# A change to a kernel

A Trainium2 kernel in raw Bass. Each change is traced through the code before it is run; then its result is given, and at the end why.

## The inputs

From the reference program:

~~~python
D_MODEL = 2048
BATCH = 1
SEQ = 512
DEPTH = 1
D_MIX = D_MODEL
WIDTH_A = D_MIX // 2
WIDTH_B = D_MIX - WIDTH_A
CHUNK = 128
HEADS_A = 8
DH_A = WIDTH_A // HEADS_A
HEADS_B = 16
DH_B = WIDTH_B // HEADS_B
Q_BLOCK = 128
EPS = 1e-6
SPLIT_SIZES = (WIDTH_A, WIDTH_A, WIDTH_A, WIDTH_B, WIDTH_B, WIDTH_B, WIDTH_B, HEADS_B)
D_IN = sum(SPLIT_SIZES)
DEPTH_2 = 2
GRID_W = 64
CTX_LEN = 256
GLA_HEADS = 4
GLA_DK = 256
GLA_DV = 256
GLA_KEY_W = GLA_HEADS * GLA_DK
GLA_VAL_W = GLA_HEADS * GLA_DV
GLA_GATE_RANK = 16
GLA_TAU = 16.0
GLA_CHUNK = 64
CONV_W = D_MODEL // 2
CONV_K = 3
POOL_W = D_MODEL
POOL_WINDOWS = (2, 4, 8, 16)
POOL_GROUP = POOL_W // len(POOL_WINDOWS)
E_SIZES = (GLA_KEY_W, GLA_VAL_W, GLA_GATE_RANK, GLA_GATE_RANK, GLA_KEY_W, GLA_VAL_W,
           CONV_W, CONV_W, CONV_W, CONV_W)
E_IN = sum(E_SIZES)
E_STATE_COLS = GLA_KEY_W + GLA_VAL_W + 2 * GLA_GATE_RANK
E_MIX = GLA_VAL_W + CONV_W
O_IN = 2 * POOL_W
LN_EPS = 1e-5
_drawn_inputs = setup_inputs
def setup_inputs(seed=0):
    out = dict(first_inputs(seed))
    for name, value in second_inputs(seed + 1).items():
        if name != "x":
            out[name + "_2"] = value
    return out
def setup_inputs(seed=0):
    import zlib
    import numpy as np
    out = dict(_drawn_inputs(seed))
    spreads = {}
    factors = {'b_ada': 4.917,
     'ln_v_b': 8.0,
     'ctx_2': 8.0,
     'c_ctx_2': 8.0,
     'b_ada_2': 6.424,
     'w_gate_f_2': 8.0,
     'b_gate_f_2': 8.0,
     'w_gate_b_2': 8.0,
     'b_gate_b_2': 8.0,
     'gla_norm_w_2': 47.913,
     'pool_scale_2': 46.305}
    for name, (base, spread) in spreads.items():
        noise = np.random.default_rng([zlib.crc32(name.encode()), seed]).standard_normal(out[name].shape)
        drawn = base * np.exp(spread * noise) if base else spread * noise
        out[name] = jnp.asarray(drawn.astype(out[name].dtype))
    for name, factor in factors.items():
        out[name] = (out[name] * factor).astype(out[name].dtype)
    return out
~~~

## The kernel

This version passes the check below. Parts that the changes do not touch are left out, as marked.

~~~python
import numpy as np
import concourse.bass as bass
from concourse import mybir
P = 128
D = 2048
S = 512
SC = 256
KT = D // P
GC = 512
NT = S // P
NTC = SC // P
EPS, LN_EPS = 1e-6, 1e-5
ALPHA = float(np.float32(4.0 ** 0.25))
TAU = 16.0
HEADS_A, HEADS_B, DH_B = 8, 16, 64
GLA_HEADS, DK = 4, 256
GRID_R, GRID_W = 8, 64
# ... lines 18 to 22 left out
def plan():
    g = []
    def add(name, w, col, n, mode, operand, kt=KT, tile0=0, tok=S, width=GC):
# ... lines 26 to 57 left out
    kc = 0
# ... lines 59 to 63 left out
    hosts = [("f", 0), ("q", 0), ("q", 1), ("k", 0), ("k", 1), ("v", 0), ("v", 1), ("gb", 0), ("gb", 1),
# ... lines 65 to 71 left out
GROUPS, FIRST, CHUNKS = plan()
DVE_EVAC = ("wo1", "wo2", "wo3", "xp", "pool")
N_START = 8
VEC = {}
# ... lines 76 to 86 left out
assert KT in [T_HEAD + sum(T_LEVEL[:n + 1]) for n in range(len(LEVELS))]
# ... lines 88 to 125 left out
TMP = 0
AT_X_TOK, AT_START, AT_WS_RAW = 0, 8192, 16384
AT_RSTD_X, AT_PARK = 6144, 6656
START_RING, SLABS, SLAB = 6, 4, 4
AT_VA, AT_K, AT_V, AT_WST, AT_BS, AT_F, AT_FQ = 2048, 6144, 10240, 14336, 15360, 16384, 16896
AT_NEGF, AT_LOGIT, AT_PT, AT_OTOK, AT_STAGE = 2048, 3072, 4096, 5120, 14336
ST_Q, ST_HIGH, ST_LOW = 0, 1, 2
# ... lines 133 to 138 left out
AT_RT, AT_WG, AT_VE, AT_ST, AT_VH, AT_G, AT_E, AT_M, AT_AM, AT_R, AT_QB = (
    2048, 2560, 3072, 7168, 8192, 9216, 10240, 11264, 13312, 15360, 15872)
AT_CONV, CONV_SLOTS = 3072, 7
AT_ROWS, AT_GATE = 2048, 4352
AT_OUT = 8704
ARENA = 17408
class Build:
# ... lines 146 to 157 left out
        self.acc = sb("acc", [P, 2, 2, GC])
# ... lines 159 to 164 left out
        self.small = sb("small", [P, 96])
# ... lines 166 to 168 left out
        self.stage = [nc.alloc_sbuf_tensor_at("stage_even", [P, 3, S], f32r, offset=acc_at),
                      nc.alloc_sbuf_tensor_at("stage_odd", [P, 3, S], f32r, offset=arena_at + 4 * AT_STAGE)]
        self.ps = nc.alloc_psum_tensor("ps", [P, 8, GC], f32)
# ... lines 172 to 187 left out
    def at(self, word, *shape):
        n = 1
        for k in shape:
            n *= k
        assert word + n <= ARENA, (word, shape)
        v = self.arena[:, word:word + n]
        if len(shape) == 2:
            v = v.rearrange("p (a b) -> p a b", a=shape[0])
        if len(shape) == 3:
            v = v.rearrange("p (a b c) -> p a b c", a=shape[0], b=shape[1])
        return v
    def sem(self, name):
        if name not in self.sems:
            self.sems[name] = self.nc.alloc_semaphore(name)
        return self.sems[name]
    def weight(self, g):
        name, _, part = g["w"].partition(".")
        w = self.A[name]
        w = w[0, int(part)] if part else w[0]
# ... lines 207 to 211 left out
    return (0, 1, 2, 3) if slab < SLABS - 1 else (0, 2, 1, 3)
def slab_input(B, slab):
    return B.at(TMP if slab % 2 else AT_VA, SLAB, S)
def ordinal(n):
# ... lines 216 to 221 stand in the diff
def sync_program(B, sp):
    A, sem, at = B.A, B.sem, B.at
    sp.dma_start(B.const[:, :], A["const"]).then_inc(sem("const_in"), 16)
    sp.dma_start(at(AT_X_TOK, NT, D), A["x"][0].rearrange("(n p) d -> p n d", p=P)).then_inc(sem("x_in"), 16)
# ... lines 226 to 238 left out
    c = GROUPS[FIRST["f"]]["part"] * GC
# ... lines 240 to 267 left out
    def modulation(n, m):
        part, o = GROUPS[n]["part"], ordinal(n)
# ... lines 270 to 279 left out
    def stream(n, middle=None):
        pairs = GROUPS[n]["kt"] // 2
        before = n and GROUPS[n - 1]["part"] is not None
# ... lines 283 to 315 left out
    def attention_turn(r, k):
        g = GROUPS[attention_first(k)]
        def f_row(q, h):
            sp.wait_ge(sem("logits"), r * 16 + (32 * k + 8 * q + 4 * h + 4))
# ... lines 320 to 388 left out
    for n, name in enumerate(names):
# ... lines 390 to 404 left out
        if name == "f":
            sp.wait_ge(sem("op_tile"), KT)
            sp.wait_ge(sem("va_used"), 4 * SLABS)
            for r, v in enumerate(("ln_v_g", "ln_v_b")):
                sp.dma_start(at(TMP, 2, 1024)[:, r, :], A[v].to_broadcast([P, 1024])).then_inc(sem("ln_rows_in"), 16)
# ... lines 410 to 429 left out
def gate_weights(B, sp, dst, cols, signal):
    for d, (w, b) in enumerate((("w_gate_f_2", "b_gate_f_2"), ("w_gate_b_2", "b_gate_b_2"))):
# ... lines 432 to 435 left out
def head_rows(h):
    own, other = (slice(DH_B * (x % 2), DH_B * (x % 2 + 1)) for x in (h, h + 1))
    return own, other
def head_source(B, h):
    own, _ = head_rows(h)
    return B.Y[own, 8 + h // 2, :], B.at(AT_K, 8, S)[own, h // 2, :]
def pool_program(B, pool):
    nc, sem, at = B.nc, B.sem, B.at
    pool.wait_ge(sem("acc_step"), 6)
    for b in range(4 * SLABS):
        g, kt = va_block(b)
        if b >= RAW:
            pool.wait_ge(sem("va_used"), b - RAW + 1)
        pool.dma_start(B.w_raw[:, b % RAW, :, :],
# ... lines 450 to 455 stand in the diff
        q, k = head_source(B, h)
        if h == 0:
            pool.wait_ge(sem("part_summed"), o)
        elif h == 1:
# ... lines 460 to 463 left out
        nc.gpsimd.tensor_copy(stage[own, ST_Q, :], q)
        nc.gpsimd.tensor_copy(stage[own, ST_HIGH, :], k)
        nc.gpsimd.drain().then_inc(sem("stage_high"), 1)
        nc.gpsimd.tensor_tensor(stage[own, ST_LOW, :], k, stage[own, ST_HIGH, :].bitcast(mybir.dt.float32),
                                mybir.AluOpType.subtract)
# ... lines 469 to 475 left out
    nc.gpsimd.memset(B.small[0:1, 95:96], 0.0).then_inc(sem("gates_cleared"), 1)
# ... lines 477 to 481 left out
    nc.gpsimd.memset(B.small[0:1, 95:96], 0.0).then_inc(sem("gates_cleared"), 1)
def row_loads(B, act):
    A, sem = B.A, B.sem
# ... lines 485 to 511 left out
def scalar_program(B, act):
    nc, sem, at, ps, Y = B.nc, B.sem, B.at, B.ps, B.Y
    ACT = mybir.ActivationFunctionType
    f32 = mybir.dt.float32
    Act = nc.scalar.activation
    def high_tile(c, width):
# ... lines 518 to 520 left out
        if c >= RING:
            act.wait_ge(sem("w_used"), c - RING + 1)
        Act(B.w_hi[:, c % RING, 0:width], B.w_raw[:, raw, c % 2, 0:width], ACT.Copy).then_inc(sem("hi_done"), 1)
    def step(n, t):
        c, k, width = GROUPS[n]["kc"], GROUPS[n]["kt"], GROUPS[n]["width"]
        after = GROUPS[n + 1]["width"] if n + 1 < len(GROUPS) else 0
# ... lines 527 to 530 left out
    def ahead(n):
        c, k, width = GROUPS[n]["kc"], GROUPS[n]["kt"], GROUPS[n]["width"]
        after = GROUPS[n + 1]["width"] if n + 1 < len(GROUPS) else 0
        if k == KT and after == width and not early(n) and not split_behind(n, 0) \
                and GROUPS[n]["name"] not in ("wo1", "ck", "cv", "wo2", "wo3"):
            with act.Fori(0, 2) as r:
                for t in range(c + 4, c + 12):
# ... lines 538 to 540 left out
                    act.wait_ge(sem("w_used"), r * 8 + (t - RING + 1))
                    Act(B.w_hi[:, t % RING, 0:width], B.w_raw[:, raw, t % 2, 0:width],
                        ACT.Copy).then_inc(sem("hi_done"), 1)
# ... lines 544 to 552 left out
    def split_beside(n, t):
        g = GROUPS[n]
        for operand, k in split_behind(n, t):
            if g["name"] == "gb" and t in (0, 8):
                act.wait_ge(sem("tmp_free"), tmp_uses(n) + t // 8)
            if g["name"] == "egb" and t == 0:
                act.wait_ge(sem("tmp_free"), tmp_uses(n) + 1)
# ... lines 560 to 566 left out
    def high_operand(k):
        Act(B.op_hi[:, k, :], Y[:, k, :], ACT.Copy).then_inc(sem("op_high"), 1)
# ... lines 569 to 574 left out
    def conv_ahead(n):
        for t in range(KT):
            high_tile(GROUPS[n]["kc"] + 4 + t, GC)
            for j in range(8):
                if CONV_AT[j] == (GROUPS[n]["i"], t):
                    act.wait_ge(sem(f"conv_in_{j}"), 16)
                    x = at(AT_CONV, CONV_SLOTS, 4, S)[:, j % CONV_SLOTS, 3, :]
                    Act(x, x, ACT.Silu).then_inc(sem("conv_gate"), 1)
            split_beside(n, t)
    def split_hi(operand, src, tok=S, tiles=KT, ready=None):
        if operand:
            last = max(x["kc"] + x["kt"] for x in GROUPS if x["operand"] == operand - 1)
            act.wait_ge(sem("w_used"), last)
        for t in range(tiles):
            Act(B.op_hi[:, t, 0:tok], src(t), ACT.Copy).then_inc(sem("op_high"), 1)
            if 4 <= t < 4 + early(first_use(operand)):
                step(first_use(operand), t - 4)
    def context_operand(k):
        last_host = FIRST["wo1"] + (2 if k < 12 else 3)
        act.wait_ge(sem("part_taken"), ordinal(last_host))
# ... lines 595 to 597 left out
        act.wait_ge(sem("w_used"), GROUPS[FIRST["wo1"] + 3]["kc"] + k + 1)
        x = at(TMP, 4, S)[:, k % 4, 0:SC]
        Act(x, context_slot(ps, k), ACT.Identity, scale=B.mod[:, 160 + k:161 + k], bias=B.mod[:, 144 + k:145 + k])\
            .then_inc(sem("modulated"), 1)
        nc.scalar.drain()
        Act(B.op_hi[:, k, 0:SC], x, ACT.Copy).then_inc(sem("op_high"), 1)
# ... lines 604 to 608 left out
    def norm():
# ... lines 610 to 620 left out
        Act(r, r, ACT.Exp, scale=-0.5).then_inc(sem("deviation"), 1)
# ... lines 622 to 693 left out
        Act(r, r, ACT.Ln, bias=B.eps[:, 0:1])
        nc.scalar.drain()
        Act(r, r, ACT.Exp, scale=-0.5).then_inc(sem("deviation"), 1)
# ... lines 697 to 699 left out
    def normed_operand():
        n = first_use(5)
        act.wait_ge(sem("w_used"), GROUPS[n]["kc"])
        for t in range(KT):
# ... lines 704 to 709 left out
            Act(B.op_hi[:, t, :], x, ACT.Copy).then_inc(sem("op_high"), 1)
# ... lines 711 to 723 left out
    Act(B.vec[:, 0:48], B.vec[:, 0:48], ACT.Silu).then_inc(sem("vec_ready"), 1)
    for t in range(KT):
        act.wait_ge(sem("turned"), t + 1)
        Act(Y[:, t, :], ps[:, 1 + t % 4, :], ACT.Copy).then_inc(sem("x_turned"), 1)
    norm()
    for slab in range(SLABS):
        for t in range(SLAB):
            k = SLAB * slab + t
            act.wait_ge(sem("modulated"), k + 1)
            Act(B.op_hi[:, k, :], slab_input(B, slab)[:, t, :], ACT.Copy).then_inc(sem("op_high"), 1)
    for c in range(4):
        high_tile(c, GROUPS[FIRST["f"]]["width"])
    for n, g in enumerate(GROUPS):
# ... lines 737 to 746 left out
        if name == "va":
            va = at(AT_VA, NT, 1024)[:, :, i * GC:(i + 1) * GC]
            if i == 0:
                act.wait_ge(sem("va_used"), 4 * (SLABS - 1) + 2)
                Act(va, ps[:, 0:4, :], ACT.Gelu).then_inc(B.bank_free[0], 1)
            else:
# ... lines 753 to 755 left out
                Act(va[:, 3, :], at(AT_PARK, S), ACT.Gelu).then_inc(B.bank_free[1], 1)
# ... lines 757 to 761 left out
        bank = 4 * (n % 2)
        free = B.bank_free[n % 2]
        if name not in DVE_EVAC:
            act.wait_ge(sem("w_used"), g["kc"] + g["kt"])
        banks = ps[:, bank:bank + 4, :]
        if name == "f":
# ... lines 768 to 770 left out
            Act(f, ps[96:112, bank, :], ACT.Identity, bias=B.bf[96:112, :]).then_inc(free, 1)
# ... lines 772 to 776 left out
            Act(f2, f2, ACT.Ln, bias=1.0).then_inc(sem("f_log"), 1)
            act.wait_ge(sem("value_variance"), 1)
            Act(B.small[:, 0:4], B.small[:, 0:4], ACT.Sqrt).then_inc(sem("value_deviation"), 1)
        if name == "q":
            if i == 0:
                act.wait_ge(sem("spilled"), 16)
            Act(Y[:, 8 + 4 * i:12 + 4 * i, :], banks, ACT.Copy, scale=DH_B ** -0.5).then_inc(free, 1)
        if name == "k":
            Act(at(AT_K, 8, S)[:, 4 * i:4 * i + 4, :], banks, ACT.Copy).then_inc(free, 1)
        if name == "v":
            Act(at(AT_V, NT, 1024)[:, :, i * GC:(i + 1) * GC], banks, ACT.Copy).then_inc(free, 1)
# ... lines 788 to 791 left out
        if name in TMP_USERS:
            act.wait_ge(sem("tmp_free"), tmp_uses(n) + 1)
            Act(at(TMP, 4, S), banks, ACT.Silu).then_inc(sem("tmp_full"), 1)
# ... lines 795 to 800 left out
        if name == "cr":
            Act(B.arena[0:32, AT_RC:AT_RC + SC], ps[0:32, bank, 0:SC], ACT.Copy).then_inc(free, 1)
        if name == "ck":
            Act(at(AT_KC, NTC, 1024)[:, :, i * GC:(i + 1) * GC], ps[:, bank:bank + 2, :], ACT.Copy).then_inc(free, 1)
        if name == "cv":
            Act(at(AT_VC, NTC, 1024)[:, :, i * GC:(i + 1) * GC], ps[:, bank:bank + 2, :], ACT.Copy).then_inc(free, 1)
            if i == 1:
                from_mod(3)
        if name == "r":
            act.wait_ge(sem("gates_cleared"), 2)
            Act(B.arena[0:32, AT_RT:AT_RT + S], ps[0:32, bank, :], ACT.Copy).then_inc(free, 1)
        if name == "ek":
            act.wait_ge(sem("spilled"), 80)
            Act(Y[:, 4 * i:4 * i + 4, :], banks, ACT.Copy).then_inc(free, 1)
        if name == "eq":
            Act(Y[:, 8 + 4 * i:12 + 4 * i, :], banks, ACT.Copy, scale=DK ** -0.5).then_inc(free, 1)
        if name == "ev":
            Act(at(AT_VE, NT, 1024)[:, :, i * GC:(i + 1) * GC], banks, ACT.Copy).then_inc(free, 1)
        if name == "gt":
            Act(at(AT_GATE, KT, S)[:, 4 * i:4 * i + 4, :], banks, ACT.Silu).then_inc(free, 1)
# ... lines 821 to 851 left out
UNITS = NT * HEADS_B
def attention_scalar(B, act):
    nc, sem, at, ps, Y = B.nc, B.sem, B.at, B.ps, B.Y
    ACT = mybir.ActivationFunctionType
    Act = nc.scalar.activation
    logit, p_t = at(AT_LOGIT, 2, S), at(AT_PT, 2, S)
    kc = GROUPS[FIRST["ua"]]["kc"]
    act.sem_inc(sem("p_taken"), 1)
    act.sem_inc(sem("gate_left"), 4)
    made = 4
    def high_to(tiles):
        nonlocal made
        while made < tiles:
            c = kc + made
            if c % 2 == 0:
                act.wait_ge(B.w_in[c // 2 % RAW], 16 * (c // (2 * RAW) + 1))
# ... lines 868 to 879 stand in the diff
        else:
            act.wait_ge(sem("scores"), 4 * (h - 1) + 1)
        _, other = head_rows(h)
        _, k = head_source(B, h)
        Act(B.stage[h % 2][other, ST_HIGH, :], k, ACT.Copy).then_inc(sem("stage_other_high"), 1)
    stage_high(0)
# ... lines 886 to 912 stand in the diff
        nc.scalar.drain().then_inc(B.bank_free[n], 2)
def level_buffer(B, n):
    return B.at(TMP if n % 2 else AT_M, 4, S).rearrange("p (w a) s -> p w a s", w=2)
def gla_scalar(B, act):
    nc, sem, at, ps, Y = B.nc, B.sem, B.at, B.ps, B.Y
    ACT = mybir.ActivationFunctionType
    Act = nc.scalar.activation
    M, tmp, G, E = at(AT_M, 2, 2, S), at(TMP, 4, S), at(AT_G, 2, S), at(AT_E, 2, S)
    am = at(AT_AM, NT, S)
    tot = B.small[:, 0:16]
    first = FIRST["beside"]
    kc = GROUPS[first]["kc"]
# ... lines 925 to 927 left out
    act.wait_ge(sem("part_tile"), KT * ordinal(first))
    with act.Fori(0, GLA_HEADS) as i:
        made = 4
        def high_to(tiles):
            nonlocal made
            while made < tiles:
# ... lines 934 to 936 left out
                act.wait_ge(sem("w_used"), i * 32 + (c - RING + 1))
                Act(B.w_hi[:, c % RING, :], B.w_raw[:, c // 2 % RAW, c % 2, :], ACT.Copy).then_inc(sem("hi_done"), 1)
                made += 1
        def leave(k):
            act.wait_ge(sem("w_used"), i * 32 + (kc + KT * (k + 1)))
            act.wait_ge(sem("beside_stored"), i * 32 + 16 * (k + 1))
            out = B.a_raw[:, :, :, :].rearrange("p a b c -> p (a b) c")
            for b in range(4):
                Act(out[:, b, :], ps[:, b, :], ACT.Copy).then_inc(sem("beside_left"), 1)
# ... lines 946 to 949 left out
        Act(M[:, 1, :, :], Y[:, bass.ds(i * 2 + 8, 2), :], ACT.Copy).then_inc(sem("head_staged"), 1)
# ... lines 951 to 954 left out
        Act(tmp, tmp, ACT.Exp, scale=-1.0)
        high_to(6)
        nc.scalar.drain()
        for d in range(2):
            Act(tmp[:, 2 * d:2 * d + 2, :], tmp[:, 2 * d:2 * d + 2, :], ACT.Ln, bias=1.0).then_inc(sem("g_log"), 1)
        high_to(9)
        act.wait_ge(sem("totals"), i + 1)
        Act(B.small[:, 16:32], tot, ACT.Exp, scale=1.0 / TAU).then_inc(sem("block_decays"), 1)
        for n in range(len(LEVELS)):
            act.wait_ge(sem("distances"), i * len(LEVELS) + n + 1)
            x = level_buffer(B, n).rearrange("p w a s -> p (w a s)")
            Act(x, x, ACT.Exp, scale=1.0 / TAU).then_inc(sem("decays"), 1)
# ... lines 967 to 974 left out
        Act(tmp[:, 0:2, :], tmp[:, 0:2, :], ACT.Exp, scale=-1.0 / TAU)
        Act(tmp[:, 2:4, :], E, ACT.Exp, scale=1.0 / TAU).then_inc(sem("cross_decays"), 1)
        high_to(32)
        act.wait_ge(sem("cross_scores"), i + 1)
        for j in range(NT):
            if j:
                last = Act(am[:, j, 0:P * j], ps[:, 4 + j, 0:P * j], ACT.Copy)
            if j < NT - 1:
                last = Act(am[:, j, P * (j + 1):S], ps[:, 4 + j, P * (j + 1):S], ACT.Copy)
# ... lines 984 to 992 left out
        Act(at(AT_R, 1, S), at(AT_R, 1, S), ACT.Exp, scale=-0.5).then_inc(sem("o_deviation"), 1)
        high_to(36)
    nc.scalar.drain().then_inc(B.bank_free[(FIRST["egb"] - 1) % 2], GLA_HEADS + 1)
    nc.scalar.drain().then_inc(B.bank_free[FIRST["egb"] % 2], GLA_HEADS)
def tensor_program(B, pe):
    nc, sem, at, ps, Y = B.nc, B.sem, B.at, B.ps, B.Y
    f32 = mybir.dt.float32
# ... lines 1000 to 1007 stand in the diff
        return last
    def block_products(g, n, slot, t, low, taken=None):
        block, quarter = divmod(t, 4)
        if taken is not None:
            pe.wait_ge(sem("part_taken"), taken)
# ... lines 1013 to 1022 left out
    def tile_products(g, n, slot, t, low, taken=None, left=None):
        operand_low = KT * g["operand"] + g["tile0"] + t + 1
        bank = 4 * (n % 2)
# ... lines 1026 to 1028 left out
        if g["mode"] == "T":
            w, tok = g["width"], g["tok"]
            blocks = [(j, min(P, w - j * P)) for j in range((w + P - 1) // P)]
            for j, m in blocks:
# ... lines 1033 to 1036 left out
                if j == 3 and taken is not None:
                    pe.wait_ge(sem("part_taken"), taken)
# ... lines 1039 to 1047 left out
        else:
            for j in range(g["tok"] // P):
                if j == 3 and taken is not None:
                    pe.wait_ge(sem("part_taken"), taken)
# ... lines 1052 to 1060 left out
    def group(n, r=None):
# ... lines 1062 to 1065 left out
        elif n >= 2:
# ... lines 1067 to 1069 left out
        pending = n >= 2 and GROUPS[n - 2]["part"] is not None
        taken = c(ordinal(n - 1), 2) if pending else None
        hook = n >= 1 and GROUPS[n - 1]["part"] is not None
        if g["name"] in ("ek", "r") and n in (FIRST["ek"], FIRST["r"]):
            pe.wait_ge(sem("states_out"), 1 + (n == FIRST["r"]))
        for t in range(g["kt"]):
            pe.wait_ge(sem("hi_done"), c(g["kc"] + t + 1, 32))
            if by_blocks(g):
                pe.wait_ge(sem("op_tile"), KT * (g["operand"] + 1))
                block_products(g, n, (g["kc"] + t) % RING, t, g["kc"] + t + 1, taken if t == 12 else None)\
                    .then_inc(sem("w_used"), 1)
                last_sums(g["name"] == "wo3", t)
            else:
                pe.wait_ge(sem("op_high"), KT * g["operand"] + g["tile0"] + t + 1)
                tile_products(g, n, (g["kc"] + t) % RING, t, c(g["kc"] + t + 1, 32), taken if t == 0 else None)\
                    .then_inc(sem("w_used"), 1)
            if g["name"] in ("wo2", "wo3") and g["i"] == 1 and t == SHIFT_AT:
                pe.wait_ge(sem("shift_added"), ("wo2", "wo3").index(g["name"]) + 1)
# ... lines 1088 to 1099 stand in the diff
        if t == 11:
            pe.wait_ge(B.bank_free[(n - 1) % 2], (n - 1) // 2 + 1)
            pe.wait_ge(sem("squares_added"), 3 * k + 3)
            mm(ps[:, bank, :], B.ones, at(AT_SUM, S), start=True, stop=False)
            mm(ps[:, bank + 1, :], B.ones, at(AT_QSUM, S), start=True, stop=False)
        for b in {12: (0,), 13: (1,), 14: (2,), 15: (3,)}.get(t, ()):
            pe.wait_ge(sem("centred"), 7 * k + 4 + b)
            last = mm(ps[:, bank, :], B.ones, Y[:, 12 + b, :], start=False, stop=b == 3)
# ... lines 1108 to 1110 left out
            last = mm(ps[:, bank + 1, :], B.ones, at(AT_SQ, 4, S)[:, b, :], start=False, stop=b == 3)
# ... lines 1112 to 1120 left out
    def context_logits(d):
        if d == 0:
            pe.wait_ge(B.bank_free[FIRST["cr"] % 2], FIRST["cr"] // 2 + 1)
            pe.wait_ge(sem("part_taken"), ordinal(FIRST["cr"]))
# ... lines 1125 to 1147 left out
    def context_states(half):
# ... lines 1149 to 1152 left out
        else:
            pe.wait_ge(sem("ctx_keys"), 2)
            pe.wait_ge(sem("ctx_decays"), 2)
            pe.wait_ge(sem("part_taken"), ordinal(FIRST["cv"]))
# ... lines 1157 to 1206 left out
        last = turn(ps[:, 0, r * P:r * P + k], rows[0:k, r, :], k)
# ... lines 1208 to 1218 left out
        last = turn(ps[:, 5 + h // 4, h % 4 * P:(h % 4 + 1) * P], at(AT_WS_RAW, HEADS_A, P)[:, h, :])
    last.then_inc(sem("ws_turned"), 1)
    norm_squares()
    def reduce_slab(slab):
# ... lines 1223 to 1227 left out
        reduce_parts(slab % 2, ps[:, 7, :]).then_inc(sem("start_summed"), 1)
    def value_product(slab, b, k, j):
# ... lines 1230 to 1232 left out
        own = g == 1 and j == 3
# ... lines 1234 to 1262 left out
    mixer_tensor(B, pe, reduce_parts)
# ... lines 1264 to 1267 left out
    group(F["cr"])
# ... lines 1269 to 1271 left out
    group(F["r"])
    group(F["r"] + 1)
    run(F["eq"], 1)
    run(F["ev"], 1)
# ... lines 1276 to 1282 stand in the diff
    run(F["wo2"] + 2, 1)
    run(F["xp"], 1)
    run(F["xp"] + 2, 1)
    run(F["gt"], 1)
# ... lines 1287 to 1290 left out
    for j in range(4):
        pe.wait_ge(sem("scaled"), 4 * 2 + j + 1)
        for t in range(NT):
# ... lines 1294 to 1296 left out
            for q in range(4):
                last = turn(ps[:, OUT_BANK + k % 4, q * P:(q + 1) * P], Y[:, 4 * j + q, t * P:(t + 1) * P])
            last.then_inc(sem("out_turned"), 1)
def mixer_tensor(B, pe, reduce_parts):
    nc, sem, at, ps, Y = B.nc, B.sem, B.at, B.ps, B.Y
# ... lines 1302 to 1304 left out
    o = ordinal(FIRST["v"] + 2)
    pe.wait_ge(sem("part_taken"), o - 1)
    pe.wait_ge(sem("part_tile"), KT * o)
    reduce_parts((o - 1) % 2, ps[:, 7, :]).then_inc(sem("part_summed"), 1)
# ... lines 1309 to 1318 left out
    pe.sem_inc(sem("pv"), 2)
    pe.sem_inc(sem("p_turned"), 2)
    pe.sem_inc(sem("o_turned"), 2)
def attention_tensor(B, pe, tile_products):
    nc, sem, at, ps, Y = B.nc, B.sem, B.at, B.ps, B.Y
    mm = nc.tensor.matmul
    v = at(AT_V, NT, 1024)
    logit, p_t, o_tok = at(AT_LOGIT, 2, S), at(AT_PT, 2, S), at(AT_OTOK, 2, NT, P)
    kc = GROUPS[FIRST["ua"]]["kc"]
    def tile(s):
        turn, t = divmod(s, KT)
        pe.wait_ge(sem("hi_done"), kc + s + 1)
        def left(bank):
            pe.wait_ge(sem("gate_left"), 4 * turn + bank + 1)
        tile_products(GROUPS[FIRST["ua"] + turn], 0, (kc + s) % RING, t, kc + s + 1, left=left if t == 0 else None)\
            .then_inc(sem("w_used"), 1)
# ... lines 1335 to 1339 left out
    for s in range(UNITS + 2):
        outputs = (s - 11) // 8 if s >= 11 and s % 8 == 3 else None
        if s < UNITS:
            half, b = s // 4 % 2, s % 4
            pe.wait_ge(sem("score_slots"), s + 1)
# ... lines 1345 to 1351 stand in the diff
            mm(ps[:, 4 + s % 2, 0:P * (b + 1)], queries, low, start=False, stop=True).then_inc(sem("scores"), 1)
        if s >= 2:
            u = s - 2
            pe.wait_ge(sem("p_taken"), u + 2)
            pe.wait_ge(sem("o_scaled"), u + 2)
            head = u // 4
            for c in range(u % 4 + 1):
                last = mm(ps[:, 7, DH_B * (u % 2):DH_B * (u % 2 + 1)], p_t[:, u % 2, c * P:(c + 1) * P],
                          v[:, c, DH_B * head:DH_B * (head + 1)], start=c == 0, stop=c == u % 4)
            last.then_inc(sem("pv"), 1)
        if outputs is not None:
            turn_outputs(outputs)
            if s < UNITS:
                tile(s)
        if 1 <= s < UNITS + 1:
            u = s - 1
            pe.wait_ge(sem("probs"), u + 1)
            pe.wait_ge(sem("p_taken"), u + 1)
            if outputs is not None:
                pe.wait_ge(sem("o_taken"), outputs + 1)
            for c in range(u % 4 + 1):
                last = nc.tensor.transpose(ps[:, 6, c * P:(c + 1) * P], logit[:, u % 2, c * P:(c + 1) * P], B.ident)
            last.then_inc(sem("p_turned"), 1)
        if s < UNITS and outputs is None:
            tile(s)
    turn_outputs(HEADS_B // 2 - 1)
    pe.wait_ge(sem("o_taken"), HEADS_B // 2)
def gla_tensor(B, pe, tile_products):
    nc, sem, at, ps = B.nc, B.sem, B.at, B.ps
# ... lines 1381 to 1387 left out
    kc = GROUPS[FIRST["beside"]]["kc"]
    with pe.Fori(0, GLA_HEADS) as i:
        used = 0
        def tiles(count):
            nonlocal used
            for _ in range(count):
# ... lines 1394 to 1396 left out
                def left(bank):
                    pe.wait_ge(sem("beside_left"), i * 8 + (4 * k + bank + 1))
                tile_products(g, 0, (kc + used) % RING, t, i * 32 + (kc + used + 1), left=left if t == 0 else None)\
                    .then_inc(sem("w_used"), 1)
# ... lines 1401 to 1404 left out
        pe.wait_ge(sem("part_taken"), ordinal(FIRST["beside"]))
# ... lines 1406 to 1466 left out
def vector_program(B, dve):
    nc, sem, at, ps, Y = B.nc, B.sem, B.at, B.ps, B.Y
    ALU, AX = mybir.AluOpType, mybir.AxisListType
    f32 = mybir.dt.float32
    V = nc.vector
    def low_tile(c, width):
        dve.wait_ge(sem("hi_done"), c + 1)
        if c >= RING:
            dve.wait_ge(sem("w_used"), c - RING + 1)
        V.tensor_tensor(B.w_lo[:, c % RING, 0:width], B.w_raw[:, c // 2 % RAW, c % 2, 0:width],
                        B.w_hi[:, c % RING, 0:width].bitcast(f32), ALU.subtract).then_inc(sem("lo_done"), 1)
    def part_tile(n, t):
        part, o = GROUPS[n]["part"], ordinal(n)
        vectors = [(VEC["c"] if part < 12 else VEC["c2"])] + ([VEC["cc"]] if ctx_part(part) else [])
# ... lines 1481 to 1489 left out
        for v, first in enumerate(vectors):
            col = B.vec[:, first + t:first + t + 1]
            sums = B.acc[:, o % 2, v, :]
# ... lines 1493 to 1497 left out
    def step(n, t):
        g = GROUPS[n]
        after = GROUPS[n + 1]["width"] if n + 1 < len(GROUPS) else 0
        hosts = g["part"] is not None and g["name"] != "f"
# ... lines 1502 to 1504 left out
            low_tile(g["kc"] + 4 + t, g["width"])
        elif after:
            low_tile(g["kc"] + 4 + t, after)
# ... lines 1508 to 1513 left out
    def begun(n):
        return POOL_STEPS if n and GROUPS[n - 1]["name"] == "xp" else early(n)
    def ahead(n):
        g = GROUPS[n]
        c, k, width, part = g["kc"], g["kt"], g["width"], g["part"]
        after = GROUPS[n + 1]["width"] if n + 1 < len(GROUPS) else 0
        before = GROUPS[n - 1]["part"] if n else None
        if k == KT and after == width and not begun(n) and part is None and before is None and g["name"] != "egb" \
                and not split_behind(n, 0) and g["name"] not in ("ck", "cv", "wo3"):
            with dve.Fori(0, 2) as r:
                for t in range(8):
                    x = c + 4 + t
                    dve.wait_ge(sem("hi_done"), r * 8 + (x + 1))
                    dve.wait_ge(sem("w_used"), r * 8 + (x - RING + 1))
                    V.tensor_tensor(B.w_lo[:, x % RING, 0:width], B.w_raw[:, x // 2 % RAW, x % 2, 0:width],
                                    B.w_hi[:, x % RING, 0:width].bitcast(f32), ALU.subtract).then_inc(sem("lo_done"), 1)
        else:
            for t in range(begun(n), k):
                step(n, t)
                split_beside(n, t)
# ... lines 1534 to 1540 stand in the diff
        dve.wait_ge(sem("conv_gate"), j + 1)
        x = at(AT_CONV, CONV_SLOTS, 4, S)[:, j % CONV_SLOTS, :, :]
        u, v = (x[:, k, :].rearrange("p (r w) -> p r w", w=GRID_W) for k in (1, 2))
        tap = [B.vec[:, VEC["conv"] + 8 * k + j:VEC["conv"] + 8 * k + j + 1] for k in range(3)]
        V.tensor_tensor(x[:, 1, :], x[:, 1, :], x[:, 2, :], ALU.mult)
# ... lines 1546 to 1549 left out
        V.scalar_tensor_tensor(out=v[:, :, 1:], in0=u[:, :, :-1], scalar=tap[0], in1=v[:, :, 1:],
                               op0=ALU.mult, op1=ALU.add)
        V.drain()
        V.scalar_tensor_tensor(out=v[:, :, :-1], in0=u[:, :, 1:], scalar=tap[2], in1=v[:, :, :-1],
                               op0=ALU.mult, op1=ALU.add)
# ... lines 1555 to 1565 stand in the diff
        if part % 12 // 4 == 1:
            V.drain()
            V.tensor_scalar(B.mod[:, col:col + 4], B.mod[:, col:col + 4], 1.0, None, ALU.add)
    def split_lo(t, src, tok=S, signal=True):
        V.tensor_tensor(B.op_lo[:, t, 0:tok], src, B.op_hi[:, t, 0:tok].bitcast(f32), ALU.subtract)\
# ... lines 1571 to 1573 left out
    def modulate(operand, shift, scale, src, tok=S, ready=None):
        if operand:
            dve.wait_ge(sem("w_used"), last_use(operand - 1))
        buf = at(TMP, 4, S)
# ... lines 1578 to 1616 left out
    def add_tiles(sums, x, first=False):
# ... lines 1618 to 1628 left out
    def statistics_beside(n, t):
# ... lines 1630 to 1658 left out
        if by_blocks(g) and t in (6, 8, 12):
            block = (6, 8, 12).index(t)
            dve.wait_ge(sem("w_used"), g["kc"] + 4 * block + 4)
            V.drain()
            stream_added(n, block)
    def statistics(k):
        n = FIRST[("wo2", "wo3")[k]] + 3
        bank = 4 * ((n + 1) % 2)
# ... lines 1667 to 1673 left out
        V.scalar_tensor_tensor(out=r, in0=ps[:, bank + 1, :], scalar=1.0 / D, in1=msq,
                               op0=ALU.mult, op1=ALU.subtract).then_inc(sem("variance"), 1)
# ... lines 1676 to 1678 left out
    def norm_tiles(first, count):
# ... lines 1680 to 1683 left out
        V.drain().then_inc(sem("tile_normed"), count)
# ... lines 1685 to 1725 left out
    def context_beside(n, t):
# ... lines 1727 to 1729 left out
        if place == ("cr", 0, 6):
            m = n - 1
            dve.wait_ge(sem("w_used"), GROUPS[m]["kc"] + KT)
# ... lines 1733 to 1762 left out
    def accumulate(n):
        slab, kt = divmod(n, KT)
        sums = B.acc[:, slab % 2, :, :].rearrange("p v c -> p (v c)")
# ... lines 1766 to 1774 left out
    def slab_columns(slab):
        dve.wait_ge(sem("start_summed"), slab + 1)
        k = SLAB * slab
        bias = B.vec[:, VEC["b_ada"]:VEC["b_ada"] + 32].rearrange("p (v c) -> p v c", v=2)[:, :, k:k + SLAB]
# ... lines 1779 to 1781 left out
        V.scalar_tensor_tensor(out=B.mod[:, 16 + k:16 + k + SLAB], in0=B.mod[:, 16 + k:16 + k + SLAB], scalar=1.0,
                               in1=B.vec[:, VEC["norm_g"] + k:VEC["norm_g"] + k + SLAB], op0=ALU.add, op1=ALU.mult)
# ... lines 1784 to 1857 left out
    for n, g in enumerate(GROUPS):
# ... lines 1859 to 1872 left out
        bank = 4 * (n % 2)
        free = B.bank_free[n % 2]
        banks = ps[:, bank:bank + 4, :]
        if name in DVE_EVAC and n != FIRST["cr"] - 1:
            dve.wait_ge(sem("w_used"), g["kc"] + g["kt"])
            V.drain()
        va = at(AT_VA, NT, 1024)
        if name == "f":
# ... lines 1881 to 1891 left out
            V.tensor_scalar(B.small[:, 0:4], mv[:, :, 1], EPS, None, ALU.add).then_inc(sem("value_variance"), 1)
# ... lines 1893 to 1919 left out
        if name == "v" and i == 1:
# ... lines 1921 to 1929 left out
            V.drain().then_inc(sem("logits"), 8)
            V.drain().then_inc(sem("tmp_free"), 1)
        if name in TMP_USERS:
            dve.wait_ge(sem("tmp_full"), tmp_uses(n) + 1)
            if name == "gb" and i == 0:
                dve.wait_ge(sem("o_taken"), HEADS_B // 2)
            t = 4 * i + (8 if name == "gb" else 0)
            V.drain()
            V.tensor_tensor(Y[:, t:t + 4, :], Y[:, t:t + 4, :], at(TMP, 4, S), ALU.mult).then_inc(sem("tmp_free"), 1)
# ... lines 1939 to 1977 left out
        if name == "pool":
# ... lines 1979 to 1982 left out
            for t in range(4):
                f = 4 * i + t
                last = V.scalar_tensor_tensor(out=Y[:, f, :], in0=ps[:, bank + t, :],
                                              scalar=B.vec[:, VEC["pool_s"] + f:VEC["pool_s"] + f + 1],
                                              in1=at(AT_GATE, KT, S)[:, f, :], op0=ALU.mult, op1=ALU.mult)
            last.then_inc(free, 1)
# ... lines 1989 to 2003 stand in the diff
    V = nc.vector
    logit, neg_f, f_col, o_tok = at(AT_LOGIT, 2, S), at(AT_NEGF, 2, S), at(AT_FQ, NT, HEADS_B), at(AT_OTOK, 2, NT, P)
    kc = GROUPS[FIRST["ua"]]["kc"]
    dve.wait_ge(sem("f_cols_in"), 64)
# ... lines 2008 to 2010 left out
    def low_to(tiles):
        nonlocal made
        while made < tiles:
            c = kc + made
            dve.wait_ge(sem("hi_done"), c + 1)
            dve.wait_ge(sem("w_used"), c - RING + 1)
            V.tensor_tensor(B.w_lo[:, c % RING, :], B.w_raw[:, c // 2 % RAW, c % 2, :],
                            B.w_hi[:, c % RING, :].bitcast(mybir.dt.float32), ALU.subtract)\
                .then_inc(sem("lo_done"), 1)
            made += 1
    def gated(turn):
        i = turn % 2
        dve.wait_ge(sem("tmp_full"), turn + 1)
        V.drain()
        V.tensor_tensor(Y[:, 4 * i:4 * i + 4, :], Y[:, 4 * i:4 * i + 4, :], at(TMP, 4, S), ALU.mult)
        V.drain().then_inc(sem("tmp_free"), 1)
    for u in range(UNITS + 2):
        if u < UNITS:
# ... lines 2029 to 2033 left out
            dve.wait_ge(sem("p_turned"), u + 1)
            L = logit[:, u % 2, 0:w]
            V.scalar_tensor_tensor(out=L, in0=neg_f[:, h % 2, 0:w], scalar=f_col[:, b, h:h + 1],
                                   in1=ps[:, 4 + u % 2, 0:w], op0=ALU.subtract, op1=ALU.add)\
                .then_inc(sem("score_slots"), 1)
            V.drain()
            diag = logit[:, u % 2, w - P:w]
            V.tensor_tensor(diag, diag, B.causal, ALU.add)
            V.drain()
            V.tensor_reduce(B.small[:, 8 + u % 2:9 + u % 2], L, AX.X, ALU.max, negate=True)\
                .then_inc(sem("logits"), 1)
        if u >= 2:
            o = u - 2
            x = o % 16
            dve.wait_ge(sem("probs"), o + 1)
            V.reciprocal(B.small[:, 32 + x:33 + x], B.small[:, 16 + x:17 + x])
            V.drain()
            dve.wait_ge(sem("pv"), o + 3)
            if o % 8 == 0:
                dve.wait_ge(sem("o_turned"), o // 8 + 1)
            V.tensor_scalar(o_tok[:, o // 8 % 2, o % 4, DH_B * (o // 4 % 2):DH_B * (o // 4 % 2 + 1)],
# ... lines 2055 to 2063 stand in the diff
    nc, sem, at, ps, Y = B.nc, B.sem, B.at, B.ps, B.Y
    ALU = mybir.AluOpType
    V = nc.vector
    M, tmp, G, E = at(AT_M, 2, 2, S), at(TMP, 4, S), at(AT_G, 2, S), at(AT_E, 2, S)
    am = at(AT_AM, NT * NT, P)
    am_diag = am[:, 0:NT * NT:NT + 1, :]
    tot = B.small[:, 0:16]
    dec = B.small[:, 16:32].rearrange("p (d a b) -> p d a b", d=2, a=2)
    cum = B.small[:, 32:48].rearrange("p (d a b) -> p d a b", d=2, a=2)
    t8 = lambda x: x.rearrange("p a (b t) -> p (a b) t", t=P)
    kc = GROUPS[FIRST["beside"]]["kc"]
    dve.sem_inc(sem("heads_done"), 1)
    with dve.Fori(0, GLA_HEADS) as i:
        made = 4
        def low_to(tiles):
            nonlocal made
            while made < tiles:
                c = kc + made
                dve.wait_ge(sem("hi_done"), i * 32 + (c + 1))
                dve.wait_ge(sem("w_used"), i * 32 + (c - RING + 1))
                V.tensor_tensor(B.w_lo[:, c % RING, :], B.w_raw[:, c // 2 % RAW, c % 2, :],
                                B.w_hi[:, c % RING, :].bitcast(mybir.dt.float32), ALU.subtract)\
# ... lines 2086 to 2091 left out
        V.scalar_tensor_tensor(out=tmp[:, 0:2, :], in0=ps[:, 4:6, :], scalar=0.0, in1=tmp[:, 0:2, :],
                               op0=ALU.min, op1=ALU.subtract).then_inc(sem("logits_read"), 1)
# ... lines 2094 to 2098 left out
        V.scalar_tensor_tensor(out=tmp[:, 2:4, :], in0=ps[:, 6:8, :], scalar=0.0, in1=tmp[:, 2:4, :],
                               op0=ALU.min, op1=ALU.subtract)
# ... lines 2101 to 2111 left out
        sums = at(AT_G, 2, 2, S)
# ... lines 2113 to 2155 left out
        V.tensor_tensor(t8(tmp[:, 0:2, :]), t8(E), ends(1), ALU.subtract).then_inc(sem("block_distances"), 1)
# ... lines 2157 to 2194 left out
def pool_vector(B, dve, i, banks, free, step):
    nc, sem, at, Y = B.nc, B.sem, B.at, B.Y
    ALU = mybir.AluOpType
    V = nc.vector
# ... lines 2199 to 2202 left out
    sums = at(AT_ROWS, 4, (GRID_R + 1) * GRID_W).rearrange("p a (r w) -> p a r w", w=GRID_W)
# ... lines 2204 to 2221 left out
        last = V.scalar_tensor_tensor(out=out[:, :, r, :], in0=out[:, :, r, :], scalar=1.0 / (b - a),
                                      in1=g[:, :, r, :], op0=ALU.mult, op1=ALU.subtract)
# ... lines 2224 to 2227 left out
    B = Build(nc, A, out)
# ... lines 2229 to 2275 left out
~~~

## The check

Each version is built for the chip and then run in the instruction-level simulator with its race detector on. The run must end, and the outputs must be finite and agree with the reference within bounds. A version can fail by a data race, a semaphore race, a deadlock, NaN or inf, wrong values, a read of memory that it has not written, or a refusal by the build. The simulator fills memory that was never written with NaN and refuses most reads of bytes that still belong to an earlier tile.

## Change 1, to the kernel above

~~~diff
--- before.py
+++ after.py
@@ -216,6 +216,9 @@
     return sum(x["part"] is not None for x in GROUPS[:n])
 def ctx_part(part):
     return 12 <= part < 20
+def halves_before(o):
+    hosts = [n for n, x in enumerate(GROUPS) if x["part"] is not None][:o]
+    return sum(ctx_part(GROUPS[n]["part"]) and n + 1 != FIRST["ua"] for n in hosts)
 TMP_USERS = ("ua", "ga", "gb", "egb")
 def tmp_uses(n):
     return sum(x["name"] in TMP_USERS for x in GROUPS[:n])
@@ -450,6 +453,7 @@
                        B.weight(GROUPS[g])[:, kt:kt + 2, GROUPS[g]["col"]:GROUPS[g]["col"] + GC])\
             .then_inc(B.va_in[b % RAW], 16)
     o = ordinal(FIRST["ua"])
+    o += halves_before(o)
     for h in range(HEADS_B):
         stage = B.stage[h % 2]
         own, _ = head_rows(h)
@@ -868,12 +872,32 @@
             act.wait_ge(sem("w_used"), c - RING + 1)
             Act(B.w_hi[:, c % RING, :], B.w_raw[:, c // 2 % RAW, c % 2, :], ACT.Copy).then_inc(sem("hi_done"), 1)
             made += 1
+    def exponents(u):
+        w = P * (u % 4 + 1)
+        act.wait_ge(sem("logits"), u + 9)
+        Act(logit[:, u % 2, 0:w], logit[:, u % 2, 0:w], ACT.Exp, bias=B.small[:, 8 + u % 2:9 + u % 2],
+            accum_out=B.small[:, 16 + u % 16:17 + u % 16]).then_inc(sem("probs"), 1)
+    def taken(u):
+        w = P * (u % 4 + 1)
+        act.wait_ge(sem("p_turned"), u + 3)
+        act.wait_ge(sem("pv"), u + 1)
+        Act(p_t[:, u % 2, 0:w], ps[:, 6, 0:w], ACT.Copy).then_inc(sem("p_taken"), 1)
+    def left(turn):
+        act.wait_ge(sem("w_used"), kc + KT * (turn + 1))
+        act.wait_ge(sem("tmp_free"), turn + 1)
+        for b in range(4):
+            Act(at(TMP, 4, S)[:, b, :], ps[:, b, :], ACT.Copy).then_inc(sem("gate_left"), 1)
+    def activated(turn):
+        nc.scalar.drain()
+        Act(at(TMP, 4, S), at(TMP, 4, S), ACT.Silu if turn >= 2 else ACT.Gelu)
+        nc.scalar.drain().then_inc(sem("tmp_full"), 1)
     def pair_out(q):
         act.wait_ge(sem("o_turned"), q + 3)
         Act(Y[:, 8 + q, :], ps[:, 6, :], ACT.Copy).then_inc(sem("o_taken"), 1)
     def stage_high(h):
         if h == 0:
-            act.wait_ge(sem("part_summed"), ordinal(FIRST["ua"]))
+            o = ordinal(FIRST["ua"])
+            act.wait_ge(sem("part_summed"), o + halves_before(o))
         elif h == 1:
             act.wait_ge(sem("mixing"), HEADS_A)
             act.wait_ge(sem("mixed"), HEADS_A)
@@ -886,27 +910,21 @@
     for u in range(UNITS + 1):
         if u % 4 == STAGE_AT and u // 4 + 1 < HEADS_B:
             stage_high(u // 4 + 1)
-        if u < UNITS:
-            w = P * (u % 4 + 1)
-            act.wait_ge(sem("logits"), u + 9)
-            Act(logit[:, u % 2, 0:w], logit[:, u % 2, 0:w], ACT.Exp, bias=B.small[:, 8 + u % 2:9 + u % 2],
-                accum_out=B.small[:, 16 + u % 16:17 + u % 16]).then_inc(sem("probs"), 1)
-        if u >= 11 and u % 8 == 3:
-            pair_out((u - 11) // 8)
-        if u >= 1:
-            w = P * ((u - 1) % 4 + 1)
-            act.wait_ge(sem("p_turned"), u + 2)
-            act.wait_ge(sem("pv"), u)
-            Act(p_t[:, (u - 1) % 2, 0:w], ps[:, 6, 0:w], ACT.Copy).then_inc(sem("p_taken"), 1)
+        outputs = (u - 11) // 8 if u >= 11 and u % 8 == 3 else None
+        if outputs is not None:
+            exponents(u)
+            pair_out(outputs)
+            taken(u - 1)
+        else:
+            if u >= 1:
+                taken(u - 1)
+            if u < UNITS:
+                exponents(u)
         high_to(min(u + 3, UNITS + 4))
+        if u >= 16 and u % 16 == 0:
+            activated(u // 16 - 1)
         if u % 16 == 15:
-            turn = u // 16
-            act.wait_ge(sem("w_used"), kc + KT * (turn + 1))
-            act.wait_ge(sem("tmp_free"), turn + 1)
-            for b in range(4):
-                Act(at(TMP, 4, S)[:, b, :], ps[:, b, :], ACT.Silu if turn >= 2 else ACT.Gelu)\
-                    .then_inc(sem("gate_left"), 1)
-            nc.scalar.drain().then_inc(sem("tmp_full"), 1)
+            left(u // 16)
     high_to(UNITS + 4)
     pair_out(HEADS_B // 2 - 1)
     for n in range(2):
@@ -1000,8 +1018,12 @@
     mm = nc.tensor.matmul
     def turn(out, src, rows=P):
         return nc.tensor.transpose(out, src, B.ident[0:rows, 0:rows])
-    def reduce_parts(parity, out, vectors=2):
-        for v in range(vectors):
+    def turn_part(parity, v, bank):
+        for j in range(4):
+            last = turn(bank[:, j * P:(j + 1) * P], B.acc[:, parity, v, j * P:(j + 1) * P])
+        return last
+    def reduce_parts(parity, out):
+        for v in range(2):
             for j in range(4):
                 last = mm(out[:, 4 * v + j:4 * v + j + 1], B.acc[:, parity, v, j * P:(j + 1) * P], B.ones[:, 0:1],
                           start=True, stop=True)
@@ -1088,12 +1110,14 @@
                 mm(ps[:, 4 * ((n + 1) % 2) + 2, :], B.ones, at(AT_SUM, S), start=True, stop=True)\
                     .then_inc(sem("shift_summed"), 1)
             context_beside(n, t)
+            if hook and t == 10 and ctx_part(GROUPS[n - 1]["part"]):
+                pe.wait_ge(sem("part_half"), halves_before(ordinal(n)))
+                turn_part((ordinal(n) - 1) % 2, 1, ps[:, 4 * ((n + 1) % 2) + 3, :]).then_inc(sem("part_summed"), 1)
             if hook and t == (11 if g["name"] == "cr" else 5):
                 o = ordinal(n)
                 pe.wait_ge(sem("part_tile"), c(KT * o, 2 * KT))
                 pe.wait_ge(B.bank_free[(n - 1) % 2], c((n - 1) // 2 + 1, 1))
-                reduce_parts((o - 1) % 2, ps[:, 4 * ((n + 1) % 2) + 3, :],
-                             2 if ctx_part(GROUPS[n - 1]["part"]) else 1).then_inc(sem("part_summed"), 1)
+                turn_part((o - 1) % 2, 0, ps[:, 4 * ((n + 1) % 2) + 3, :]).then_inc(sem("part_summed"), 1)
     def last_sums(k, t):
         n = FIRST[("wo2", "wo3")[k]] + 3
         bank = 4 * ((n + 1) % 2)
@@ -1276,7 +1300,7 @@
     o = ordinal(F["beside"])
     pe.wait_ge(sem("part_taken"), o - 1)
     pe.wait_ge(sem("part_tile"), KT * o)
-    reduce_parts((o - 1) % 2, ps[:, 7, :], 1).then_inc(sem("part_summed"), 1)
+    turn_part((o - 1) % 2, 0, ps[:, 7, :]).then_inc(sem("part_summed"), 1)
     gla_tensor(B, pe, tile_products)
     run(F["egb"], 1)
     run(F["wo2"], 1)
@@ -1345,7 +1369,7 @@
             if b == 0:
                 pe.wait_ge(sem("stage_other_high"), s // 4 + 1)
                 pe.wait_ge(sem("stage_own_low"), s // 4 + 1)
-                pe.wait_ge(sem("stage_other_low"), s // 4 + 1)
+                pe.wait_ge(sem("stage_other_low"), 2 * (s // 4 + 1))
             queries = B.stage[half][:, ST_Q, b * P:(b + 1) * P]
             high, low = (B.stage[half][:, k, 0:P * (b + 1)] for k in (ST_HIGH, ST_LOW))
             mm(ps[:, 4 + s % 2, 0:P * (b + 1)], queries, high, start=True, stop=False)
@@ -1534,7 +1558,9 @@
                 statistics_beside(n, t)
                 stream_statistics(n, t)
                 context_beside(n, t)
-                if before is not None and t == (13 if g["name"] == "cr" else max(7, begun(n))):
+                if before is not None and ctx_part(before) and t == max(7, begun(n)):
+                    take_half(before, ps[:, 4 * ((n + 1) % 2) + 3, :], ordinal(n))
+                if before is not None and t == (13 if g["name"] == "cr" or ctx_part(before) else max(7, begun(n))):
                     take_part(before, ps[:, 4 * ((n + 1) % 2) + 3, :], ordinal(n))
     def conv_tile(j):
         dve.wait_ge(sem(f"conv_in_{j}"), 16)
@@ -1555,11 +1581,27 @@
         V.drain()
         V.tensor_tensor(Y[:, 8 + j, :], x[:, 2, :], x[:, 0, :], ALU.mult).then_inc(sem("conv_done"), 1)
     def take_part(part, bank, count):
-        dve.wait_ge(sem("part_summed"), count)
-        put_part(part, bank[:, 0:4], 4 * part)
-        if ctx_part(part):
+        if count == ordinal(FIRST["ua"]):
+            dve.wait_ge(sem("part_summed"), count + halves_before(count))
+            put_part(part, bank[:, 0:4], 4 * part)
             put_part(part, bank[:, 4:8], 144 + 4 * (part - 12))
+        elif ctx_part(part):
+            dve.wait_ge(sem("part_summed"), count + halves_before(count))
+            put_part(part, row_sums(bank), 144 + 4 * (part - 12))
+        else:
+            dve.wait_ge(sem("part_summed"), count + halves_before(count))
+            put_part(part, row_sums(bank), 4 * part)
         V.drain().then_inc(sem("part_taken"), 1)
+    def take_half(part, bank, count):
+        dve.wait_ge(sem("part_summed"), count + halves_before(count) - 1)
+        sums = row_sums(bank)
+        V.drain().then_inc(sem("part_half"), 1)
+        put_part(part, sums, 4 * part)
+    def row_sums(bank):
+        sums = B.small[:, 88:92]
+        V.tensor_reduce(sums, bank.rearrange("p (j q) -> p j q", q=P), AX.X, ALU.add)
+        V.drain()
+        return sums
     def put_part(part, sums, col):
         bias = B.vec[:, VEC["b_ada"] + 4 * part:VEC["b_ada"] + 4 * part + 4]
         V.tensor_tensor(B.mod[:, col:col + 4], sums, bias, ALU.add)
@@ -1989,15 +2031,14 @@
             if i == 3:
                 last_tiles(7)
 STAGE_AT = 1
-def stage_low(B, dve, h):
+def stage_low(B, dve, h, parts=(0, 1)):
     dve.wait_ge(B.sem("stage_high"), h + 1)
     own, other = head_rows(h)
     q, k = head_source(B, h)
-    for part, x, high in ((ST_Q, q, ST_Q), (ST_LOW, k, ST_HIGH)):
-        last = B.nc.vector.tensor_tensor(B.stage[h % 2][other, part, :], x,
-                                         B.stage[h % 2][own, high, :].bitcast(mybir.dt.float32),
-                                         mybir.AluOpType.subtract)
-    last.then_inc(B.sem("stage_other_low"), 1)
+    for part, x, high in [((ST_Q, q, ST_Q), (ST_LOW, k, ST_HIGH))[n] for n in parts]:
+        B.nc.vector.tensor_tensor(B.stage[h % 2][other, part, :], x,
+                                  B.stage[h % 2][own, high, :].bitcast(mybir.dt.float32),
+                                  mybir.AluOpType.subtract).then_inc(B.sem("stage_other_low"), 1)
 def attention_vector(B, dve):
     nc, sem, at, ps, Y = B.nc, B.sem, B.at, B.ps, B.Y
     ALU, AX = mybir.AluOpType, mybir.AxisListType
@@ -2055,9 +2096,9 @@
                             ps[:, 7, DH_B * (o % 2):DH_B * (o % 2 + 1)],
                             B.small[:, 32 + x:33 + x], None, ALU.mult).then_inc(sem("o_scaled"), 1)
         low_to(min(u + 3, UNITS + 4))
-        if u % 4 == STAGE_AT and u // 4 + 1 < HEADS_B:
-            stage_low(B, dve, u // 4 + 1)
-        if u >= 16 and u % 16 == 1:
+        if STAGE_AT <= u % 4 <= STAGE_AT + 1 and u // 4 + 1 < HEADS_B:
+            stage_low(B, dve, u // 4 + 1, (u % 4 - STAGE_AT,))
+        if u >= 16 and u % 16 == 3 or u == UNITS + 1:
             gated(u // 16 - 1)
     low_to(UNITS + 4)
 def gla_vector(B, dve):
~~~

### Trace

1. Diff hunks in order.
 - `halves_before(o)`: counts context-part hosts among the first `o`, leaving out the host just before `ua`.
 - Pool: its `part_summed` threshold rises by `halves_before(o)`.
 - Scalar attention: `exponents`, `taken`, `left` and `activated` are split out. `taken(u-1)` now precedes `exponents(u)`. The gate leaves PSUM by Copy and is activated in place in TMP.
 - Tensor: `turn_part` transposes four 128-column blocks of `B.acc` into a whole bank.
 - Group hook: v=0 at t=5 (11 for `cr`), v=1 at t=10 behind `part_half`.
 - `beside`: uses `turn_part` into bank 7.
 - Scores wait for `stage_other_low` at `2*(h+1)`.
 - Vector: `take_half` at `max(7, begun(n))`. `take_part` moves to t=13 for context parts. `row_sums` writes `B.small[:, 88:92]`.
 - `stage_low` is spread over two units, and `gated` moves to u=19, 35, 51 and 65.

2. Arithmetic of `turn_part` plus `row_sums`. Source block `acc[:, parity, v, jP:(j+1)P]` is 128x128. Its transpose puts the column on the partition and the old partition on the free axis. The view `p (j q)` reduced over q gives [P,4], the same column sums as the ones-product. The source and `B.ident` are in SBUF and the output is in PSUM. The reduce reads one PSUM operand and writes SBUF fp32, which is legal. A `V.drain()` stands before `put_part` reads the sums. Who else uses small 88..91 is in left-out lines; the printed uses are 0..47 and 95.

3. Counting `part_summed`. For a group n after a context host, o = `ordinal(n)` and H = `halves_before(o)` includes that host. The t=5 increment reaches o+H-1, which `take_half` awaits. The t=10 increment reaches o+H, which `take_part` awaits. `part_half` must reach H, one per earlier half plus this one. For the host before `ua`, mixer code still calls the two-vector `reduce_parts` with one increment, and `halves_before` leaves it out. Scalar, Pool and `take_part` all use o+H there, so the counts agree.

4. Which parts are context parts? Slabs cover parts 0..7. The printed hosts are f, q0, q1, k0, k1, v0, v1, gb0, gb1. Numbering from 8 in that order gives k1=12, v0=13, v1=14, gb0=15, gb1=16, wo1=17..20. This agrees with `last_host = FIRST["wo1"] + (2 if k < 12 else 3)`: k<12 needs scale part 18, hosted by wo1+1, and k>=12 needs 19, hosted by wo1+2. The list itself is partly left out, so this is an inference. `cr` then follows part 20, not a context part, so its t=10 and t=11 order does not matter.

5. Bank reuse between halves. `take_half` does reduce, drain, `part_half`; only then does PE write v=1 into the same bank. `take_part` ends in drain and `part_taken`, and PE's j==3 write two groups on waits for `taken`. No collision on printed lines. The `part_half` threshold has no `c(...)` for a rolled loop. By step 4, q and k hooks carry parts 8..11; whether the wo1 groups are rolled stands in left-out lines.

6. Scalar attention at u=0: `exponents(0)`. At u=1, `taken(0)` needs `p_turned>=3` and `pv>=1`. PE at s=1 turns unit 0 with `probs>=1` and `p_taken>=1`, both present, so `exponents(1)` is not needed first. At u=11, outputs=0 keeps the old order: exponents, pair_out, taken. PE's transpose at s=11 wants `o_taken>=1`, given before `taken(10)`. At u=64, `taken(63)` waits `p_turned>=66`, from s=64. No cycle.

7. Gates. `left(0)` at u=15 needs `tmp_free>=1`, given in `v`, and raises `gate_left` to 8. `activated(0)` at u=16 drains, activates, and gives `tmp_full`=1. `gated(0)` at u=19 gives `tmp_free`=2, before `left(1)` at u=31. The last are `left(3)` at 63, `activated(3)` at 64 and `gated(3)` at 65 (65//16-1=3). `tmp_free` ends at 5, what gb0 asks (4+1). Sound.

8. `stage_low`: Q at u%4==1, LOW at u%4==2, two increments per head. Head h needs 2(h+1) before s=4h; the last half for h=1 comes at u=2. The initial call, in left-out lines, uses both parts by default. Closed.

9. Progress around the later `take_part`. In `ahead`, DVE runs `step(n, t)`, whose `low_tile(kc+4+t)` waits `hi_done >= kc+5+t`, then `split_beside`, `context_beside` and only then `take_part`. For part 19 this now happens in wo1+3 at t=13, against t=7 before. It therefore needs Scalar to have produced tile kc+17, Scalar's own step 13.

10. Who waits for that part? `context_operand(k)` for k>=12 waits `part_taken >= ordinal(FIRST["wo1"]+3)`, which counts part 19, and also `w_used >= kc(wo1+3)+k+1`. The second wait is met once PE finishes tile k of wo1+3, so the function is written to trail that group tile by tile. If Scalar reaches k=12 beside step 12, it stops there before high tile kc+17. DVE's step 13 then waits for `hi_done`, never reaches `take_part`, and Scalar never resumes: a cycle. Beside step 13, the high tile is issued, but DVE's own low split of operand tile 12, if it stands in `split_beside` or `context_beside` of that step, still precedes `take_part` and waits for Scalar. A lag of two or more steps avoids it. `split_behind` is left out, so the exact step is not printed. Under the old t=7 this cycle could not form at k=12.

11. A second place: `max(7, begun(n))` with PE's new wait at t=10. Previously a group's wait on `taken` was for a taking that DVE did in the group before. If `begun(n)` is 12 for a group behind a context host, DVE's early low tiles need `w_used` past the tile where PE stands at `part_half`. With `begun` up to about 8 it is harmless. `early` is left out.

12. Weighing: values, counts and gate order hold on the printed lines. The weak point is liveness: `take_part` for part 19 at t=13 against `context_operand(12)`, then `part_half` at t=10 against `begun`. The first looks likely given the tile-by-tile `w_used` wait, though the deciding schedule is unprinted. The forecast is a hang with Scalar at `part_taken`, Vector behind it and PE starved; if the context operand lags enough, the version should pass.

Verdict before the run: it deadlocks (chance of passing: 48 in 100).

### Result

The version passed the check. It also gave the right result on a Trainium2 chip.

## Why change 1 passed

A near version read memory that it had not written, or went out of bounds:

~~~text
RuntimeError: Attempt to read data for sbuf tensor acc (id: 13) accessed memory that's potentially conflicting with
  - stage_even_49 (line 169, 
~~~

From that version to this one:

~~~diff
--- before.py
+++ after.py
@@ -454,4 +454,5 @@
             .then_inc(B.va_in[b % RAW], 16)
     o = ordinal(FIRST["ua"])
+    o += halves_before(o)
     for h in range(HEADS_B):
         stage = B.stage[h % 2]
@@ -896,5 +897,6 @@
     def stage_high(h):
         if h == 0:
-            act.wait_ge(sem("part_summed"), ordinal(FIRST["ua"]))
+            o = ordinal(FIRST["ua"])
+            act.wait_ge(sem("part_summed"), o + halves_before(o))
         elif h == 1:
             act.wait_ge(sem("mixing"), HEADS_A)
~~~

The easiest place to break is the reuse of the accumulator's bytes. `stage_even` is allocated at `offset=acc_at`, so head 0's staging writes land on `B.acc`, which the part sums still need. Two waits on `part_summed` guard it, in Pool and in `stage_high(0)`.

This change makes a context part increment `part_summed` twice, so an old count now means an earlier moment. By the trace's inferred numbering (f, q0, q1, k0, k1, v0, v1 carry parts 8 to 14), `ordinal(FIRST["ua"])` is 7. The increments run 1 to 4 for f to k0, 5 and 6 for k1, 7 and 8 for v0, and 9 for the mixer's `reduce_parts`. A wait for 7 passes after v0's first half, with v0's second half and all of v1's sum still to be read from `acc`.

The near version waits for plain `ordinal(FIRST["ua"])`, and its message is exactly a read of `acc` conflicting with `stage_even`. The message does not name the reader. `stage_even` spans 3 x 512 = 1536 of the 2048 words of `acc`, that is both vectors of parity 0 and the first of parity 1. By the same numbering v1's sums lie in parity 0 and v0's second half lies in the last 512 words, outside it. The reader is therefore likely an access to v1's sums. Here `o += halves_before(o)` and `o + halves_before(o)` raise both waits to 9, the last read before staging. The rule comes from the code: a counting wait that alone guards an access must be rescaled when its producer gains increments ahead of the one it stands for. The liveness doubts of steps 10 and 11 did not materialise in the run.

The trace in hindsight. Step 10 went wrong. From `act.wait_ge(sem("w_used"), GROUPS[FIRST["wo1"] + 3]["kc"] + k + 1)` it concluded that `context_operand` trails that group tile by tile, and took up `context_operand(12)` beside step 12 and beside step 13. A threshold only says the earliest moment at which the wait can pass; it does not say where the call stands in Scalar's stream. The step itself conceded that a lag of two steps breaks the cycle, so the printed lines gave a condition for a hang and no hang. Step 12 nevertheless called it likely.

Step 11 had the same weakness: it supposed a `begun(n)` of 12 with no printed line giving that value behind a context host.

Step 3 counted `part_summed` correctly but never asked what the Pool and Scalar waits protect. The two lines `nc.alloc_sbuf_tensor_at("stage_even", ..., offset=acc_at)` and `mm(out[...], B.acc[...])` show it: staging overwrites the sums. That was the riskiest access, and its closing line was in the diff.

To carry over. When a change adds increments to a counting semaphore, recompute every wait on it, and for each one name the aliased bytes it guards and the last reader it must cover. A threshold alone does not place an instruction in its engine's stream, so it cannot establish a deadlock cycle.
